# A change to a kernel

A Trainium2 kernel in Tile. Each change is traced through the code before it is run; then its result is given, and at the end why.

## The inputs

From the reference program:

~~~python
D_MODEL = 2048
BATCH = 1
SEQ = 256
DEPTH = 1
HEAD_DIM = 128
SB_HEADS = 6
SB_BLOCK = 128
DIL_GROUPS = ((128, 1), (512, 4), (2048, 16))
DIL_HEADS_PER_GROUP = 2
DIL_HEADS = DIL_HEADS_PER_GROUP * len(DIL_GROUPS)
GLA_HEADS = 4
GLA_DK = 128
GLA_DV = 256
GLA_GATE_RANK = 16
GLA_GATE_TAU = 16.0
GLA_CHUNK = 64
N_BRANCH = 3
D_FF = -(-8 * D_MODEL // (3 * 256)) * 256
N_MOD = 6
EPS = 1e-6
SB_W = SB_HEADS * HEAD_DIM
DIL_W = DIL_HEADS * HEAD_DIM
DIL_OUT_W = DIL_HEADS_PER_GROUP * HEAD_DIM
GLA_QK_W = GLA_HEADS * GLA_DK
GLA_V_W = GLA_HEADS * GLA_DV
IN_SPLITS = (SB_W, SB_W, SB_W, DIL_W, DIL_W, DIL_W, GLA_QK_W, GLA_QK_W, GLA_V_W, GLA_V_W, GLA_GATE_RANK, N_BRANCH * D_MODEL)
IN_WIDTH = sum(IN_SPLITS)
kernel_name = "hybrid_sb_dilated_gla_adaln_block"
_drawn_inputs = setup_inputs
def setup_inputs(seed: int = 0) -> dict:
    key = jax.random.key(seed)
    ks = jax.random.split(key, 20)
    L, D = DEPTH, D_MODEL
    def normal(k, shape, scale):
        return jax.random.normal(k, shape, jnp.float32) * scale
    return {
        "x": normal(ks[0], (BATCH, SEQ, D), 1.0),
        "c": normal(ks[1], (BATCH, D), 1.0),
        "w_ada": normal(ks[2], (L, D, N_MOD * D), 0.5 * D ** -0.5),
        "b_ada": normal(ks[3], (L, N_MOD * D), 0.02),
        "norm1_gain": 1.0 + normal(ks[4], (L, D), 0.02),
        "norm2_gain": 1.0 + normal(ks[5], (L, D), 0.02),
        "w_in": normal(ks[6], (L, D, IN_WIDTH), D ** -0.5),
        "sb_q_gain": 1.0 + normal(ks[7], (L, HEAD_DIM), 0.02),
        "sb_k_gain": 1.0 + normal(ks[8], (L, HEAD_DIM), 0.02),
        "dil_q_gain": 1.0 + normal(ks[9], (L, HEAD_DIM), 0.02),
        "dil_k_gain": 1.0 + normal(ks[10], (L, HEAD_DIM), 0.02),
        "w_gla_a": normal(ks[11], (L, GLA_GATE_RANK, GLA_QK_W), GLA_GATE_RANK ** -0.5),
        "b_gla_a": normal(ks[12], (L, GLA_QK_W), 0.02),
        "gla_out_gain": 1.0 + normal(ks[13], (L, GLA_DV), 0.02),
        "w_br_sb": normal(ks[14], (L, SB_W, D), SB_W ** -0.5),
        "w_br_dil": normal(ks[15], (L, DIL_OUT_W, D), DIL_OUT_W ** -0.5),
        "w_br_gla": normal(ks[16], (L, GLA_V_W, D), GLA_V_W ** -0.5),
        "w_out": normal(ks[17], (L, D, D), D ** -0.5),
        "w_ffn_in": normal(ks[18], (L, D, 2 * D_FF), D ** -0.5),
        "w_ffn_out": normal(ks[19], (L, D_FF, D), D_FF ** -0.5),
    }
def setup_inputs(seed=0):
    import zlib
    import numpy as np
    out = dict(_drawn_inputs(seed))
    spreads = {}
    factors = {'norm1_gain': 8.0,
     'norm2_gain': 8.0,
     'sb_q_gain': 28.673,
     'sb_k_gain': 30.827,
     'dil_q_gain': 8.0,
     'dil_k_gain': 8.0,
     'w_gla_a': 2.965,
     'b_gla_a': 41.957,
     'gla_out_gain': 8.0}
    for name, (base, spread) in spreads.items():
        noise = np.random.default_rng([zlib.crc32(name.encode()), seed]).standard_normal(out[name].shape)
        drawn = base * np.exp(spread * noise) if base else spread * noise
        out[name] = __import__('jax').numpy.asarray(drawn.astype(out[name].dtype))
    for name, factor in factors.items():
        out[name] = (out[name] * factor).astype(out[name].dtype)
    return out
~~~

## The kernel

This version passes the check below. Parts that the changes do not touch are left out, as marked.

~~~python
from contextlib import ExitStack, contextmanager, nullcontext
import numpy as np
import concourse.bass as bass
import concourse.tile as tile
from concourse import mybir
from concourse.masks import make_identity
from concourse._compat import with_exitstack
F32 = mybir.dt.float32
F32R = mybir.dt.float32r
U8 = mybir.dt.uint8
AF = mybir.ActivationFunctionType
ALU = mybir.AluOpType
AX = mybir.AxisListType
P = 128
T = 256
NT = T // P
D = 2048
KC = D // P
DFF = 5632
NB = 512
EPS = 1e-6
COL_A = 7680
COL_G = 7696
N_SB = 6
N_DIL = 6
N_GLA = 4
SEG_SHIFT1, SEG_SCALE1, SEG_GATE1, SEG_SHIFT2, SEG_SCALE2, SEG_GATE2 = range(6)
RATE_IN, RATE_MID, RATE_FFN = 0.8, 0.6, 0.4
DEFER = 4
AHEAD = 4000
WARM = (22, 43, 10, 3)
FIN = 13
GROUPS = ((0, 3), (3, 7), (7, 11), (11, 16))
PIECES = ((0, 3), (3, 4), (7, 4), (11, 2), (13, 3))
GLA_LEVELS = (1, 2, 4, 8, 16, 32, 64)
NFF = 11
RANK = 16
# ... lines 38 to 58 left out
def trunk(ctx: ExitStack, tc: tile.TileContext, I, out):
    nc = tc.nc
    const = ctx.enter_context(tc.tile_pool(name="const", bufs=1))
    slot = ctx.enter_context(tc.tile_pool(name="slot", bufs=1))
    wp = ctx.enter_context(tc.tile_pool(name="wp", bufs=4))
    sp = ctx.enter_context(tc.tile_pool(name="sp", bufs=3))
    psa = ctx.enter_context(tc.tile_pool(name="psa", bufs=4, space=bass.MemoryType.PSUM))
    psm = ctx.enter_context(tc.tile_pool(name="psm", bufs=4, space=bass.MemoryType.PSUM))
    far = ctx.enter_context(tc.tile_pool(name="far", bufs=1, space=bass.MemoryType.DRAM))
    uid = [0]
    def nm(base):
        uid[0] += 1
        return f"{base}_{uid[0]}"
    def S(tag, shape, dtype=F32):
        return slot.tile(shape, dtype, tag=tag, name=nm(tag))
    def small(shape, dtype=F32, bufs=8):
        return sp.tile(shape, dtype, tag="tiny", name=nm("tiny"), bufs=bufs)
    def scr(shape, dtype=F32):
        return sp.tile(shape, dtype, tag="scr", name=nm("scr"))
    def acc_bank(shape=None):
        return psa.tile(shape or [P, NB], F32, tag="acc", name=nm("acc"))
    def misc_bank(shape):
        return psm.tile(shape, F32, tag="misc", name=nm("misc"))
    @contextmanager
    def prio(offset=AHEAD):
        with tc.high_priority(offset=offset):
            start = tc.cur_priority
            yield
            n = tc.cur_priority - start
        tc.cur_priority += n
    state = {"rate": 0.0}
    bg = []
    after = []
    later = []
    def tick(n):
        state["due"] = state.get("due", 0.0) + n
        while state["due"] >= 1.0:
            state["due"] -= 1.0
            for work in (bg, after):
                if work and next(work[0], "end") == "end":
                    work.pop(0)
    def flush():
        while bg or after:
            tick(1)
    def load_weights(src, k0, k1, b, w=NB, spare=(), ahead=True):
        parts = []
        step = (2 * NB) // w
        with prio() if ahead else nullcontext():
            for ka in range(k0, k1, step):
                n = min(step, k1 - ka)
                raw = raw_tile(src, ka, b, n)
                i = len(spare) - (k1 - ka)
                if i >= 0:
                    hi = S(spare[i], [P, step, w], F32R)
                    lo = S(spare[i + 1], [P, step, w], F32R)
                else:
                    hi, lo = halves_room()
                with tc.issue_after(state["casts_after"]) if "casts_after" in state else nullcontext():
                    halve(hi[:, :n, :], lo[:, :n, :], raw[:, :n, :])
                parts += [(hi[:, i, :], lo[:, i, :]) for i in range(n)]
        return parts
    rooms = {"extra": (), "n": 0}
    def raw_tile(src, ka, b, n=2):
        i = rooms["n"] % (4 + len(rooms["extra"]))
        rooms["n"] += 1
        if i < 4:
            raw = wp.tile([P, 2, NB], F32, tag="raw", name=nm("raw"))
        else:
            raw = S(rooms["extra"][i - 4], [P, 2, NB])
        nc.sync.dma_start(raw[:, :n, :], src[b][:, ka : ka + n, :])
        return raw
    def halves_room():
        return [wp.tile([P, 2, NB], F32R, tag=tag, name=nm(tag), bufs=4) for tag in ("whi", "wlo")]
    def halve(hi, lo, raw):
        nc.scalar.copy(hi, raw)
        state["split"] = in_order(lo, raw, hi.bitcast(F32), op=ALU.subtract)
    def in_order(*args, **kw):
        with tc.issue_after(state["split"].ins) if "ordered" in state else nullcontext():
            return nc.vector.tensor_tensor(*args, **kw)
    def mm3(ps, lh, ll, rh, rl, start, stop, seeded=False):
        nc.tensor.matmul(ps, lh, rh, start=start, stop=False, skip_group_check=seeded)
        nc.tensor.matmul(ps, lh, rl, start=False, stop=False, skip_group_check=seeded)
        state["mm"] = nc.tensor.matmul(ps, ll, rh, start=False, stop=stop, skip_group_check=seeded)
    def block(pss, act, src, k0, k1, b, base=0, w=None, tiles=range(NT), go_on=False, more=False, seeded=False, steps={}):
        if w is None:
            w = load_weights(src, k0, k1, b)
        for k in range(k0, k1):
            if (k - k0) % 2 == 0 and tiles[-1] == NT - 1:
                tick(state["rate"])
            if k - k0 == DEFER and later:
                with tc.issue_after(state["mm"].ins), prio():
                    later.pop()()
            if k in steps:
                with tc.issue_after(state["mm"].ins), prio(2 * AHEAD):
                    steps[k]()
            wh, wl = w[k - k0]
            for t in tiles:
                h, l = act(base + k, t)
                mm3(pss[t], h, l, wh, wl, k == k0 and not go_on, k == k1 - 1 and not more, seeded)
    def split_from_psum(hi, lo, ps):
        nc.scalar.copy(hi, ps)
        nc.vector.tensor_tensor(lo, ps, hi.bitcast(F32), op=ALU.subtract)
    ident = const.tile([P, P], F32, name="ident")
    make_identity(nc, ident)
    made = next(i for i in reversed(nc.cur_bb.bb.instructions) if i.engine == mybir.EngineType.Pool)
    eps_c = const.tile([P, 3], F32, name="eps_c")
    nc.vector.memset(eps_c[:, 2:3], 1.0)
    ones_r = const.tile([P, P], F32R, name="ones_r")
# ... lines 167 to 170 left out
    nc.scalar.preload_act_table_set("natural_log_exp_and_others")
    first = prio(40000)
    first.__enter__()
    def by_chunk(name):
        return I[name].rearrange("o (k p) -> (o k) p", p=P)
    crow = S("H7", [P, P])
    nc.sync.dma_start(crow[0:KC, :], by_chunk("c"))
    c_ps = misc_bank([P, KC])
    c_turn = nc.tensor.transpose(c_ps, crow[:KC, :], ident[:KC, :KC])
    csil = const.tile([P, KC], F32, name="csil")
# ... lines 181 to 184 left out
    nc.vector.tensor_mul(csil, ctmp, c_ps)
    first.__exit__(None, None, None)
    rows = S("H6", [P, P])
    brow = S("H5", [P, P])
    vec = const.tile([P, 58], F32, name="vec")
    bada = const.tile([P, 96], F32, name="bada")
# ... lines 191 to 205 left out
    def turn_vectors():
        cols_ps = misc_bank([P, 64])
        nc.tensor.transpose(cols_ps[:, :58], rows[:58, :], ident[:58, :58])
        nc.scalar.copy(vec, cols_ps[:, :58])
        bada_ps = misc_bank([P, 96])
        state["row_turn"] = nc.tensor.transpose(bada_ps, brow[:96, :], ident[:96, :96])
        nc.scalar.copy(bada, bada_ps)
    def rsqrt_parts(ss, inv_n, shape):
        v = small(shape)
        nc.vector.tensor_scalar(v, ss, inv_n, EPS, op0=ALU.mult, op1=ALU.add)
        y = small(shape)
        nc.scalar.activation(y, v, AF.Ln)
        nc.scalar.activation(y, y, AF.Exp, scale=-0.5)
        z = small(shape)
        nc.vector.scalar_tensor_tensor(z, y, y, v, op0=ALU.mult, op1=ALU.mult)
        nc.vector.tensor_scalar(z, z, -0.5, 1.5, op0=ALU.mult, op1=ALU.add)
        return y, z
    def rsqrt(ss, inv_n, shape):
        v = small(shape)
        nc.vector.tensor_scalar(v, ss, inv_n, EPS, op0=ALU.mult, op1=ALU.add)
        y = small(shape)
        nc.scalar.activation(y, v, AF.Ln)
        nc.scalar.activation(y, y, AF.Exp, scale=-0.5)
        z = small(shape)
        nc.vector.tensor_mul(z, y, y)
        nc.vector.tensor_mul(z, z, v)
        nc.vector.tensor_scalar(z, z, -0.5, 1.5, op0=ALU.mult, op1=ALU.add)
        nc.vector.tensor_mul(y, y, z)
        return y
    w_ada = I["ada_rest"]
    def ada_mac(acc, raw, k):
        c = csil[:, k : k + 1]
        if k == 0:
            nc.vector.tensor_scalar(acc, raw, c, None, op0=ALU.mult)
        else:
            nc.vector.scalar_tensor_tensor(acc, raw, c, acc, op0=ALU.mult, op1=ALU.add)
    ADA_TAGS = ("T4", "T5", "OS0", "OS1", "OS2", "OD")
    mod1 = const.tile([P, 2, KC], F32, name="mod1")
    def ada_group(k0, k1, tags=ADA_TAGS, between=None):
        n = k1 - k0
        sh, sc = mod1[:, 0, k0:k1], mod1[:, 1, k0:k1]
        count = 0
        pieces = -(-n // 4)
        for i in range(pieces):
            a = k0 + n * i // pieces
            m = k0 + n * (i + 1) // pieces - a
            w = m * P
            acc = S("ada", [P, 2, w])
            for k in range(KC):
                with prio():
                    raw = S(tags[count % len(tags)], [P, 2, w])
                    nc.sync.dma_start(raw, I[f"ada_{a}_{m}"][k])
                    with tc.issue_after(state["macs_after"]) if "macs_after" in state else nullcontext():
                        ada_mac(acc, raw, k)
                count += 1
                if k < KC - 1:
                    yield
            if between is not None:
                between()
            with prio():
                c = slice(a - k0, a - k0 + m)
                sums = small([P, 2, m])
                for j in range(2):
                    turned_sums(sums[:, j, :], acc[:, j, :])
                finish_columns(sums[:, 0, :], sh[:, c], SEG_SHIFT1, a)
                finish_columns(sums[:, 1, :], sc[:, c], SEG_SCALE1, a, ROW_N1)
            yield
        gains[GROUPS.index((k0, k1))] = (sh, sc)
    def column_sum(ps, acc):
        return nc.tensor.matmul(ps, acc, ones[:, 0:1], start=True, stop=True)
    def turned_sums(dst, acc, behind=None):
        n = dst.shape[1]
        ps = misc_bank([P, n, P])
        for i in range(n):
            with tc.issue_after(behind) if behind is not None else nullcontext():
                nc.tensor.transpose(ps[:, i, :], acc[:, i * P : (i + 1) * P], ident)
        nc.vector.reduce_sum(dst, ps, axis=AX.X)
    def finish_columns(ps, dst, seg, k0, gain_row=None):
        n = dst.shape[1]
        o = seg * KC + k0
        nc.vector.tensor_tensor(dst, ps, bada[:, o : o + n], op=ALU.add)
        if gain_row is not None:
            g = vec[:, gain_row + k0 : gain_row + k0 + n]
            state["finish"] = nc.vector.scalar_tensor_tensor(dst, dst, 1.0, g, op0=ALU.add, op1=ALU.mult)
    ring = {"tags": ("AR0", "AR1"), "n": 0}
    def araw(shape, dtype=F32):
        ring["n"] += 1
        return S(ring["tags"][ring["n"] % len(ring["tags"])], shape, dtype)
    macs = []
    def mac():
        acc, j, k, raw, done = macs.pop(0)
        with tc.issue_after(state["split"].ins):
            ada_mac(acc[j], raw, k)
        if done is not None:
            after.append(done)
    def ada_segment_steps(acc, seg, done):
        for k in range(KC):
            for j in range(2):
                while len(macs) >= len(ring["tags"]):
                    mac()
                raw = araw([P, 2 * NB])
                c0 = (seg - 2) * D + j * 2 * NB
                with prio():
                    nc.sync.dma_start(raw, w_ada[k * P : (k + 1) * P, c0 : c0 + 2 * NB])
                macs.append((acc, j, k, raw, done if (k, j) == (KC - 1, 1) else None))
                yield
    def last_macs():
        while macs:
            mac()
            yield
    xT = [S(f"T{j}", [P, 4, T]) for j in range(4)]
    xin = [S(f"A{9 + j}", [P, 2, NB]) for j in range(4)]
    def load_x():
        for t in range(NT):
            for hf in range(2):
                nc.sync.dma_start(
                    xin[2 * t + hf].rearrange("p a b -> p (a b)"),
                    I["x"][t * P : (t + 1) * P, hf * 2 * NB : (hf + 1) * 2 * NB],
                )
    def norm1():
        act = nc.scalar.activation
        part = small([P, 2, NT])
        for t in range(NT):
            for hf in range(2):
                junk = S(f"H{t}", [P, 2, NB])
                act(junk, xin[2 * t + hf], AF.Square, accum_out=part[:, hf, t : t + 1])
        v, y, z, r = (small([P, NT]) for _ in range(4))
        col = lambda a, t: a[:, t : t + 1]
        for t in range(NT):
            act(col(v, t), part[:, 0, t : t + 1], AF.Identity, bias=part[:, 1, t : t + 1])
# ... lines 336 to 353 left out
    def keep_warm(n):
        ps = acc_bank()
        for _ in range(n):
            state["warm"] = nc.tensor.matmul(ps, ones_r, wide, start=True, stop=True)
    wide = S("H2", [P, NB], F32R)
    nc.vector.tensor_copy(wide, ones[:, 0:1].to_broadcast([P, NB]))
    hT = ([S(f"H{j}", [P, 4, T], F32R) for j in range(4)], [S(f"H{4 + j}", [P, 4, T], F32R) for j in range(4)])
    def make_h(k, sh, sc, early=False):
        src = xT[k // 4][:, k % 4, :]
        hf = scr([P, T])
        hi = hT[0][k // 4][:, k % 4, :]
        done = nc.scalar.activation(hi, src, AF.Identity, bias=sh, scale=sc)
        state.setdefault("h_first", done)
        state["h_hi"] = done
        if early:
            nc.vector.tensor_scalar(hf, src, sc, sh, op0=ALU.mult, op1=ALU.add)
        else:
            nc.scalar.activation(hf, src, AF.Identity, bias=sh, scale=sc)
        state["h_lo"] = nc.vector.tensor_tensor(hT[1][k // 4][:, k % 4, :], hf, hi.bitcast(F32), op=ALU.subtract)
    def h_at(k, t):
        c = slice(t * P, (t + 1) * P)
        return hT[0][k // 4][:, k % 4, c], hT[1][k // 4][:, k % 4, c]
    w_in = I["w_in"]
    A = [None] * 13
# ... lines 378 to 380 left out
    LAST = len(GROUPS) - 1
    def proj_block(g, b, w=None, carry=False):
        k0, k1 = GROUPS[g]
        go_on = bool(carried)
        pss = carried.pop() if go_on else [acc_bank() for _ in range(NT)]
        seeded = g == LAST and not go_on
# ... lines 387 to 391 left out
        block(pss, h_at, w_in, k0, k1, b, w=w, go_on=go_on, more=carry, seeded=seeded)
# ... lines 393 to 405 left out
    def h_group(g):
        k0, k1 = GROUPS[g]
        sh, sc = gains[g]
        for k in range(k0, k1):
            make_h(k, sh[:, k - k0 : k - k0 + 1], sc[:, k - k0 : k - k0 + 1], g == 0)
    early = []
    def first_group():
        k0, n = GROUPS[0]
        w = n * P
        tags = tuple(f"A{j}" for j in range(9)) + ADA_TAGS
        raws = []
        def load(ks):
            for k in ks:
                raw = S(tags[k % len(tags)], [P, 2, w])
                nc.sync.dma_start(raw, I[f"ada_{k0}_{n}"][k])
                raws.append(raw)
        load(range(0, 3))
        early.extend(load_weights(w_in, 0, 2, orders[0][0], ahead=False))
# ... lines 424 to 441 left out
        def last_mac(q):
            return ada_mac(acc[:, :, chunk(q)], raws[KC - 1][:, :, chunk(q)], KC - 1)
# ... lines 444 to 477 left out
    qg_sb = const.tile([P, 2], F32, name="qgains")
# ... lines 479 to 492 left out
        for _ in nxt:
# ... lines 494 to 510 left out
    def head(c, t):
        return A[c // 4][:, t, (c % 4) * P : (c % 4 + 1) * P]
    def head2(c):
        return A[c // 4][:, :, (c % 4) * P : (c % 4 + 1) * P]
    def heads(b):
        return A[b].rearrange("p t (h d) -> p t h d", d=P)
# ... lines 517 to 519 left out
        places, o = [], 0
        for b, h0, h1, _ in parts:
# ... lines 522 to 530 left out
        for (b, h0, h1, _), c in zip(parts, places):
# ... lines 532 to 536 left out
    def qk_turn(parts, behind=None):
        for b, h0, h1, gain in parts:
            for h in range(h0, h1, 2):
                ps = misc_bank([P, NT, 2, P])
                for t in range(NT):
                    for i in range(2):
                        with tc.issue_after(behind) if behind is not None else nullcontext():
                            nc.tensor.transpose(ps[:, t, i, :], heads(b)[:, t, h + i, :], ident)
                nc.scalar.activation(heads(b)[:, :, h : h + 2, :], ps, AF.Copy, scale=gain(h))
# ... lines 546 to 552 left out
        hi = [o[:, 0] for o in os_]
        lo = [o[:, 1] for o in os_]
        qk_turn(sb_parts, state["mm"].ins)
        both = causal.unsqueeze(1).to_broadcast([P, 2, P])
        def on_diagonal(x):
            d = x.rearrange("p (b c) -> p b c", c=P)[:, 0:3:2, :]
            nc.vector.tensor_mul(d, d, both)
# ... lines 560 to 591 left out
        raw = scr([P, KC, RANK])
# ... lines 593 to 596 left out
        ps = misc_bank([P, T])
# ... lines 598 to 644 left out
        def at(x, h, t):
            return x[:, h * T + t * P : h * T + (t + 1) * P]
        def scatter_diagonal():
            for t in range(NT):
                ps = misc_bank([P, N_GLA, P])
                for h in range(N_GLA):
                    nc.tensor.matmul(ps[:, h, :], at(kT, h, t), at(qT, h, t), start=True, stop=True)
                nc.vector.copy_predicated(
                    sc_same[:, t * N_GLA : (t + 1) * N_GLA, :],
                    lvl[:, len(GLA_LEVELS), :].unsqueeze(1).to_broadcast([P, N_GLA, P]), ps
                )
# ... lines 656 to 694 left out
        def vh(h, t):
            return A[11 + h // 2][:, t, (h % 2) * T : (h % 2 + 1) * T]
# ... lines 697 to 717 left out
    def dilated():
        qk_turn(dil_parts, state["mm"].ins)
        prob = [S(f"T{j}", [P, 2, W3]) for j in range(3)]
        mx = const.tile([P, NT, N_DIL], F32, name="dmax")
        sm = const.tile([P, NT, N_DIL], F32, name="dsum")
# ... lines 723 to 741 left out
        G = lambda x, g: x[:, :, 2 * g : 2 * g + 2]
# ... lines 743 to 752 left out
    def mixture_rows(prob, sm, lse, den, spans):
        G = lambda x, g: x[:, :, 2 * g : 2 * g + 2]
        coef = const.tile([P, NT, N_DIL], F32, name="dcoef")
        for g in range(3):
            nc.vector.tensor_mul(G(coef, g), G(sm, g), den)
        nc.vector.reciprocal(coef, coef)
        nc.vector.tensor_mul(coef, coef, lse)
        for h in range(N_DIL):
            p = prob[h // 2][:, h % 2, :]
            for t, (a, b) in enumerate(spans):
                nc.vector.tensor_scalar(p[:, a:b], p[:, a:b], coef[:, t, h : h + 1], None, op0=ALU.mult)
# ... lines 764 to 782 left out
    def columns(seg, acc):
        for _ in range(4):
            yield
        v = const.tile([P, KC], F32, name=nm("mod2"))
        for i in range(0, KC, 4):
            turned_sums(v[:, i : i + 4], acc[:, i * P : (i + 4) * P], state["mm"].ins)
            yield
        finish_columns(v, v, seg, 0, ROW_N2 if seg == SEG_SCALE2 else None)
        mod2[seg] = v
    def rows_of(name, seg, acc):
# ... lines 793 to 798 left out
        for _ in range(4):
            yield
        for q in quarters:
            ps = misc_bank([P, NB])
            for c in (slice(0, T), slice(T, NB)):
                hl = S("T6", [P, 2, T], F32R)
                hi, lo = hl[:, 0, :], hl[:, 1, :]
                nc.scalar.copy(hi, q[:, c])
                nc.vector.tensor_tensor(lo, q[:, c], hi.bitcast(F32), op=ALU.subtract)
                yield
                yield
                with tc.issue_after(state["mm"].ins):
                    nc.tensor.matmul(ps[:, c], ones_r, hi, start=True, stop=False)
                    nc.tensor.matmul(ps[:, c], ones_r, lo, start=False, stop=True)
            nc.scalar.copy(q, ps)
            yield
        state[name] = quarters
    def halves(acc):
        return [acc[:, : 2 * NB], acc[:, 2 * NB :]]
    def background():
        for seg in (SEG_SHIFT2, SEG_GATE1, SEG_SCALE2):
            if seg == SEG_GATE1:
                acc = [S(f"T{4 + j}", [P, 2 * NB]) for j in range(2)]
                yield from ada_segment_steps(acc, seg, rows_of("gate1", seg, acc))
            else:
                acc = S("ada", [P, D])
                yield from ada_segment_steps(halves(acc), seg, columns(seg, acc))
        yield from last_macs()
    bg.append(background())
    for b in range(0, 3):
# ... lines 829 to 839 left out
    state["rate"] = RATE_MID
    ring["tags"] = ("AR0", "AR1", "KC", "OD")
    rr = []
    for j in range(2):
        pss = [acc_bank() for _ in range(NT)]
        block(pss, h_at, w_in, 0, KC, 13 + j)
        r = S(f"A{j}", [P, NT, NB])
        with prio():
            for t in range(NT):
                nc.scalar.copy(r[:, t, :], pss[t])
        rr.append(r)
        if j == 0:
            groups = dilated()
    gtags = (("A2", "A3", "A4"), ("A7", "A8", "T0"))
    gates = {}
    def gate_block(n, br):
        pss = [acc_bank() for _ in range(NT)]
        block(pss, h_at, w_in, 0, KC, 15 + 4 * br + n)
        g = S(gtags[n % 2][br], [P, NT, NB])
        with prio():
            for t in range(NT):
                if n == 0:
                    nc.scalar.copy(g[:, t, :], pss[t])
                else:
                    nc.scalar.activation(g[:, t, :], pss[t], AF.Sigmoid)
        gates[n, br] = g
    gate_block(0, 0)
    mixture_rows(*groups)
    gate_block(0, 1)
    ring["tags"] = ("AR0", "AR1", "KC", "KD")
    od = mixture(groups[0])
    gate_block(0, 2)
# ... lines 872 to 874 left out
    for j in range(2):
# ... lines 876 to 878 left out
        for t in range(NT):
            o = og[t].rearrange("p h d -> p (h d)")[:, j * NB : (j + 1) * NB]
            nc.vector.tensor_mul(o, o, sg[:, t, :])
    gtag = (("A11", "A12"), ("A5", "A6"))
    for j in range(2):
        hi = S(gtag[0][j], [P, 4, T], F32R)
        lo = S(gtag[1][j], [P, 4, T], F32R)
        for t in range(NT):
            o = og[t].rearrange("p h d -> p (h d)")
            ps = misc_bank([P, 4, P])
            for i in range(4):
                c = 4 * j + i
                nc.tensor.transpose(ps[:, i, :], o[:, c * P : (c + 1) * P], ident)
            for par in range(2):
                gcol = vec[:, ROW_GG + par : ROW_GG + par + 1]
                src = ps[:, par:4:2, :]
                dh = hi[:, par:4:2, t * P : (t + 1) * P]
                dl = lo[:, par:4:2, t * P : (t + 1) * P]
                nc.scalar.activation(dh, src, AF.Copy, scale=gcol)
                nc.vector.scalar_tensor_tensor(dl, src, gcol, dh.bitcast(F32), op0=ALU.mult, op1=ALU.subtract)
        ogT[0].append(hi)
        ogT[1].append(lo)
    def sb_at(k, t):
        c = slice(t * P, (t + 1) * P)
        return sb_hi[k // 2][:, k % 2, c], sb_lo[k // 2][:, k % 2, c]
    def dil_at(k, t):
        c = slice(t * P, (t + 1) * P)
        return od[:, 0, k, c], od[:, 1, k, c]
    def gla_at(k, t):
        c = slice(t * P, (t + 1) * P)
        return ogT[0][k // 4][:, k % 4, c], ogT[1][k // 4][:, k % 4, c]
    ytags = (("A9", "A10"), ("A0", "A1"), ("T1", "T2"), ("A5", "A6"))
    yT = []
    def transpose_split(src, hi, lo, t):
        ps = misc_bank([P, 4, P])
        for i in range(4):
            nc.tensor.transpose(ps[:, i, :], src[:, i * P : (i + 1) * P], ident)
        c = slice(t * P, (t + 1) * P)
        split_from_psum(hi[:, :, c], lo[:, :, c], ps)
    def y_block(n):
        y = S("T3", [P, NT, NB])
        for br, (src, kc, act) in enumerate(
            ((I["w_br_sb"], 6, sb_at), (I["w_br_dil"], 2, dil_at), (I["w_br_gla"], 8, gla_at))
        ):
            pss = [misc_bank([P, NB]) if br == 1 else acc_bank() for _ in range(NT)]
            block(pss, act, src, 0, kc, n)
            with prio():
                for t in range(NT):
                    g = gates[n, br][:, t, :]
# ... lines 928 to 932 left out
        hi = S(ytags[n][0], [P, 4, T], F32R)
        lo = S(ytags[n][1], [P, 4, T], F32R)
        def turn():
            for t in range(NT):
                transpose_split(y[:, t, :], hi, lo, t)
# ... lines 938 to 950 left out
    def y_at(k, t):
        c = slice(t * P, (t + 1) * P)
        return yT[k // 4][0][:, k % 4, c], yT[k // 4][1][:, k % 4, c]
    while "gate1" not in state:
# ... lines 955 to 957 left out
    x2ss = const.tile([P, NT, 4], F32, name="x2ss")
    def residual(n, t, ps):
        xr = x2[n][:, t, :]
        tmp = scr([P, NB])
        nc.vector.tensor_mul(tmp, gate1[n], ps)
        nc.vector.tensor_add(xr, xr, tmp)
        junk = scr([P, NB])
        nc.scalar.activation(junk, xr, AF.Square, accum_out=x2ss[:, t, n : n + 1])
        nc.sync.dma_start(x2_far[:, n, t], xr)
    x2_far = far.tile([P, 4, NT, NB], F32, name="x2_far")
    def turn_x2(n, t):
        ps = misc_bank([P, 4, P])
        for i in range(4):
            nc.tensor.transpose(ps[:, i, :], x2[n][:, t, i * P : (i + 1) * P], ident)
        return ps
    def keep_turned(n):
        for t in range(NT):
            nc.scalar.copy(turned[n][:, :, t * P : (t + 1) * P], turn_x2(n, t))
    def norm2_steps(t):
        ss = small([P, 1])
        nc.vector.reduce_sum(ss, x2ss[:, t, :], axis=AX.X)
        r, r2 = rsqrt_parts(ss, 1.0 / D, [P, 1])
        diag = scr([P, P])
        nc.vector.tensor_scalar(diag, ident, r, r2, op0=ALU.mult, op1=ALU.mult)
        c = slice(t * P, (t + 1) * P)
        got = {}
        def turn():
            got["last"] = turn_x2(3, t)
        def norm():
            ps = misc_bank([P, P])
            nc.tensor.matmul(ps, ones, diag, start=True, stop=True)
            rows = scr([P, P])
            nc.scalar.copy(rows, ps)
            for j in range(KC // 4):
                xs, hf = scr([P, 4, P]), scr([P, 4, P])
                src = turned[j][:, :, c] if j < 3 else got["last"]
                nc.vector.tensor_tensor(xs, src, rows.unsqueeze(1).to_broadcast([P, 4, P]), op=ALU.mult)
                for i in range(4):
                    k = 4 * j + i
                    if i % 2:
                        nc.vector.tensor_scalar(
                            hf[:, i, :], xs[:, i, :], sc2[:, k : k + 1], sh2[:, k : k + 1], op0=ALU.mult, op1=ALU.add
                        )
                    else:
                        nc.scalar.activation(
                            hf[:, i, :], xs[:, i, :], AF.Identity, bias=sh2[:, k : k + 1], scale=sc2[:, k : k + 1]
                        )
                hi = h2[0][j][:, :, c]
                nc.scalar.copy(hi, hf)
                nc.vector.tensor_tensor(h2[1][j][:, :, c], hf, hi.bitcast(F32), op=ALU.subtract)
        return {4: turn, 9: norm}
    h2 = ([S(f"H{j}", [P, 4, T], F32R) for j in range(4)], [S(f"H{4 + j}", [P, 4, T], F32R) for j in range(4)])
    turned = [S(f"A{13 + n}", [P, 4, T]) for n in range(3)]
    for n in range(4):
        xr = S(("A2", "A3", "A4", "A8")[n], [P, NT, NB])
        nc.sync.dma_start(xr, I["x"][:, n * NB : (n + 1) * NB].rearrange("(t p) c -> p t c", p=P))
        x2.append(xr)
    for n in range(3):
        pss = [acc_bank() for _ in range(NT)]
        block(pss, y_at, I["w_out"], 0, KC, n)
        with prio():
            for t in range(NT):
                residual(n, t, pss[t])
        later.append(lambda n=n: keep_turned(n))
    w = load_weights(I["w_out"], 0, KC, 3, spare=("T0", "T3", "OS0", "OS1", "OS2", "OD", "A7", "A11"))
    flush()
    sh2, sc2 = mod2[SEG_SHIFT2], mod2[SEG_SCALE2]
    steps = {8: later.pop()}
    for t in range(NT):
        ps = acc_bank()
        block({t: ps}, y_at, None, 0, KC, 0, w=w, tiles=(t,), steps=steps)
        with prio(2 * AHEAD):
            residual(3, t, ps)
            steps = norm2_steps(t)
    def h2_at(k, t):
        c = slice(t * P, (t + 1) * P)
        return h2[0][k // 4][:, k % 4, c], h2[1][k // 4][:, k % 4, c]
    ftags = ["A0", "A1", "A5", "A6", "A7", "A9", "A10", "A11", "A12", "T0", "T1", "T2", "T3", "T4", "T5",
             "OS0", "OS1", "OS2", "OD", "KD", "H0", "H1"]
    w_ff = I["w_ffn_in"]
    def gate2_bg():
        acc = halves(S("ada", [P, D]))
        yield from ada_segment_steps(acc, SEG_GATE2, rows_of("gate2", SEG_GATE2, acc))
        yield from last_macs()
    state["rate"] = RATE_FFN
    ring["tags"] = ("AR0", "AR1", "KC")
    act = []
    act_sums = []
    LATE = {8: ("KC", "AR0"), 9: ("AR1", "A15")}
    def left_sums(tags, scratch, xh, xl):
        hi, lo = (S(tag, [P, 4, 2, P], F32R) for tag in tags)
        full, raw = S(scratch[0], [P, 4, T]), S(scratch[1], [P, 4, 2, P])
        nc.vector.tensor_tensor(full, xh.bitcast(F32), xl.bitcast(F32), op=ALU.add)
        (a0, a1), (b0, b1) = ([full[:, c : c + 2, t * P : (t + 1) * P] for t in range(NT)] for c in (0, 2))
        nc.vector.tensor_tensor(raw[:, 0], a1, b1, op=ALU.add)
        nc.vector.tensor_tensor(raw[:, 1], raw[:, 0], a0, op=ALU.subtract)
        nc.vector.tensor_tensor(raw[:, 2], a0, a1, op=ALU.subtract)
        nc.vector.tensor_tensor(raw[:, 3], b0, raw[:, 1], op=ALU.subtract)
        nc.scalar.copy(hi, raw)
        nc.vector.tensor_tensor(lo, raw, hi.bitcast(F32), op=ALU.subtract)
        return hi, lo
    def paired(act, sums, places, src, b0, b1, p0, p1, k1):
        (c11, c21), (c12, c22) = p0, p1
        n = len(sums)
        side, held = misc_bank([P, NB]), scr([P, NB])
        def halved(raw):
            hi, lo = halves_room()
            halve(hi, lo, raw)
            return hi, lo
        def differ(x, y, tag=None, into=None):
            d = S(tag, [P, 2, NB]) if into is None else into
            state["split"] = in_order(d, x, y, op=ALU.subtract)
            return d
        with prio():
            raws = {(c, b, g): raw_tile(src, 4 * g + c, b) for c, b in ((0, b0), (0, b1), (2, b1), (2, b0)) for g in range(n)}
            raws = [[raws[c, b, g] for c in (0, 2) for b in (b0, b1)] for g in range(n)]
            t1 = [differ(r[1], r[0], p[0]) for p, r in zip(places, raws)]
            t2 = [differ(r[3], t, p[1]) for p, r, t in zip(places, raws, t1)]
            first = [halved(r[0]) for r in raws] + [halved(t) for t in t1]
            t3 = [differ(r[3], r[1], p[0]) for p, r in zip(places, raws)]
            first += [halved(t) for t in t2] + [halved(r[2]) for r in raws] + [halved(t) for t in t3]
        rest = []
        for q in range(2 * n):
            g, k = q % n, 4 * n + 2 * q
            if q < n:
                with prio():
                    differ(raws[g][2], t2[g], into=t2[g])
            w = load_weights(src, k, k + 2, b0)
            with prio():
                rest.append((w, halved(raws[g][3] if q < n else t2[g])))
        def add(dst):
            with prio(2 * AHEAD):
                nc.vector.tensor_tensor(dst, c21, held, op=ALU.add)
        def times(ps, left, right, g, start=False):
            hi, lo = right
            for i in range(2):
                h, l = left(g, i)
                mm3(ps, h, l, hi[:, i, :], lo[:, i, :], start and i == 0, i == 1, seeded=True)
        def product(ps, left, start=False):
            for g in range(n):
                times(ps, left, first.pop(0), g, start and g == 0)
        total = lambda q: lambda g, i: (sums[g][0][:, q, i, :], sums[g][1][:, q, i, :])
        part = lambda c, t: lambda g, i: act(4 * g + c + i, t)
        product(c11, part(0, 0), True)
        with prio(2 * AHEAD):
            nc.scalar.copy(c21, c11)
        product(side, total(0), True)
        with prio(2 * AHEAD):
            nc.scalar.copy(held, side)
        product(c21, total(1))
        add(c12)
        product(c11, part(2, 0))
        product(c21, total(2))
        add(c22)
        for q, (w, right) in enumerate(rest):
            k = 4 * n + 2 * q
            block(p0, act, None, k, k + 2, 0, w=w, go_on=True, more=True, seeded=True)
            if q < n:
                times(c12, total(3), right, q)
            else:
                times(c21, part(2, 1), right, q - n)
        block(p0, act, src, 8 * n, k1, b0, go_on=True, seeded=True)
    for i in range(NFF):
        pg = [acc_bank() for _ in range(NT)]
        if i == 0:
            w = load_weights(w_ff, 0, KC, 0, spare=("A12", "KD", "A9", "A10", "A0", "A1", "T1", "T2"))
            for t in range(NT):
                block(pg, h2_at, None, 0, KC, 0, w=w, tiles=(t,), steps=steps if t == 0 else {})
            bg.append(gate2_bg())
            pu = [acc_bank() for _ in range(NT)]
        else:
            pu = [acc_bank() for _ in range(NT)]
            state["rate"] = (2 if i < 7 else 4) * RATE_FFN
            paired(h2_at, h2_sums, [("A13", "A14")], w_ff, i, NFF + i, pg, pu, KC)
            state["rate"] = 0.0
            if i in LATE:
                assert not macs
                with prio():
                    act_sums.append(left_sums(LATE[i], ("A13", "A14"), *act[i - min(LATE)]))
        sgs = []
        with prio():
            for t in range(NT):
                sg = scr([P, NB])
                nc.scalar.activation(sg, pg[t], AF.Silu)
                sgs.append(sg)
        if i == 0:
            block(pu, h2_at, w_ff, 0, KC, NFF)
            h2_sums = [left_sums(("A2", "A3"), ("A13", "A14"), h2[0][0], h2[1][0])]
            rooms["extra"] = ("A4", "A8")
            state["ordered"] = True
        else:
            block(pu, h2_at, w_ff, 4, KC, NFF + i, go_on=True, seeded=True)
        hi = S(ftags[2 * i], [P, 4, T], F32R)
        lo = S(ftags[2 * i + 1], [P, 4, T], F32R)
        with prio():
            for t in range(NT):
                nc.vector.tensor_mul(sgs[t], sgs[t], pu[t])
        def turn(sgs=sgs, hi=hi, lo=lo):
            for t in range(NT):
                transpose_split(sgs[t], hi, lo, t)
        later.append(turn)
        act.append((hi, lo))
    x2 = []
    for n in range(4):
        xr = S(f"H{4 + n}", [P, NT, NB])
        nc.sync.dma_start(xr, x2_far[:, n])
        x2.append(xr)
    def act_at(k, t):
        c = slice(t * P, (t + 1) * P)
        return act[k // 4][0][:, k % 4, c], act[k // 4][1][:, k % 4, c]
    LASTK, LASTC = 4, NB // 2
    def add_out(n, t, ps, a=0, end=NB, base=0, store=True):
        tmp = scr([P, end - a])
        nc.vector.tensor_mul(tmp, gate2[n][:, a:end], ps[:, a - base : end - base])
        xr = x2[n][:, t, a:end]
        nc.vector.tensor_add(xr, xr, tmp)
        if store:
            nc.sync.dma_start(out[t * P : (t + 1) * P, n * NB + a : n * NB + end], xr)
    KF = 4 * NFF
    CUT = KF - 14
    w_fo = I["w_ffn_out"]
    K0 = 4 * len(act_sums)
    for n in range(4):
        if n % 2 == 0:
            rooms["extra"] = ("A4", "A8", "H2", "H3")[: 2 + n]
            both = [[acc_bank() for _ in range(NT)] for _ in range(2)]
            paired(act_at, act_sums, [("A13", "A14"), ("A2", "A3")], w_fo, n, n + 1, *both, KF)
        pss = both[n % 2]
        if n == 3:
            rooms["extra"] = ()
            block(pss, act_at, w_fo, K0, CUT, n, more=True, go_on=True, seeded=True)
            w = load_weights(w_fo, CUT, KF, n, spare=("H2", "H3", "H4", "H5", "A2", "A3"))
            block(pss, act_at, None, CUT, KF, 0, w=w, tiles=(0,), go_on=True, seeded=True)
            with prio():
                add_out(n, 0, pss[0])
            block(pss, act_at, None, CUT, KF - LASTK, 0, w=w, tiles=(1,), go_on=True, more=True, seeded=True)
            side = acc_bank()
            for cols, ps in ((slice(0, NB - LASTC), pss[1][:, : NB - LASTC]), (slice(NB - LASTC, NB), side[:, :LASTC])):
                for k in range(KF - LASTK, KF):
                    wh, wl = w[k - CUT]
                    h, l = act_at(k, 1)
                    mm3(ps, h, l, wh[:, cols], wl[:, cols], k == KF - LASTK and cols.start > 0, k == KF - 1, seeded=True)
                if cols.start == 0:
                    add_out(n, 1, pss[1], end=NB - LASTC)
                    add_out(n, 1, pss[1], NB - LASTC, store=False)
            add_out(n, 1, side, NB - LASTC, base=NB - LASTC)
        else:
            if n == 1:
                block(pss, act_at, w_fo, K0, KF, n, go_on=True, seeded=True)
            if n == 0:
                flush()
                gate2 = state["gate2"]
                with prio():
                    for t in range(NT):
                        add_out(n, t, pss[t])
                continue
            kept = S("H4", [P, NT, NB])
            with prio():
                for t in range(NT):
                    nc.scalar.copy(kept[:, t, :], pss[t])
            for t in range(NT):
                add_out(n, t, kept[:, t, :])
_INS = ["x", "c", "b_ada", "norm1_gain", "norm2_gain", "sb_q_gain", "sb_k_gain", "dil_q_gain", "dil_k_gain", "w_gla_a",
        "b_gla_a", "gla_out_gain"]
def in_blocks(w, starts):
    k = w.shape[0] // P
    return np.stack([w[:, c : c + NB].reshape(k, P, NB).transpose(1, 0, 2) for c in starts])
def laid_out(w):
    blocks = lambda a: range(0, a.shape[1], NB)
    gates = [COL_G + NB * i for i in range(12)]
    out = {"w_in": in_blocks(w["w_in"], [NB * i for i in range(15)] + gates)}
    out["in_a"] = w["w_in"][:, COL_A : COL_A + RANK].reshape(KC, P, RANK).transpose(1, 0, 2)
    for name in ("w_br_sb", "w_br_dil", "w_br_gla", "w_out", "w_ffn_in", "w_ffn_out"):
        out[name] = in_blocks(w[name], blocks(w[name]))
    ada = w["w_ada"][:, : 2 * D].reshape(KC, P, 2, KC, P)
    for a, m in PIECES:
        out[f"ada_{a}_{m}"] = ada[:, :, :, a : a + m].reshape(KC, P, 2, m * P)
    out["ada_rest"] = w["w_ada"][:, 2 * D :]
    return {name: np.ascontiguousarray(a) for name, a in out.items()}
def kernel(**inputs):
    import concourse.bacc as _bacc
    from concourse.bass_utils import run_bass_kernel_spmd as _run
    nc = _bacc.Bacc("TRN2", target_bir_lowering=False, num_devices=1, dynamic_dma_scratch_size=4096)
    arrays, aps = {}, {}
    for name in _INS:
# ... lines 1243 to 1248 left out
    for name, a in arrays.items():
        aps[name] = nc.dram_tensor(name, a.shape, mybir.dt.from_np(a.dtype), kind="ExternalInput").ap()
    out = nc.dram_tensor("out", (T, D), F32, kind="ExternalOutput").ap()
# ... lines 1252 to 1256 left out
~~~

## The check

Each version is built for the chip and then run in the instruction-level simulator with its race detector on. The run must end, and the outputs must be finite and agree with the reference within bounds. A version can fail by a data race, a semaphore race, a deadlock, NaN or inf, wrong values, a read of memory that it has not written, or a refusal by the build. The simulator fills memory that was never written with NaN and refuses most reads of bytes that still belong to an earlier tile. Tile gives a tile its slot at its first write; tiles of one tag take their slots in the order in which the code first writes them, while other ready work may be reordered; a deadlock over slots is found when the kernel is built.

## Change 1, to the kernel above

~~~diff
--- before.py
+++ after.py
@@ -100,7 +100,7 @@
     def flush():
         while bg or after:
             tick(1)
-    def load_weights(src, k0, k1, b, w=NB, spare=(), ahead=True):
+    def load_weights(src, k0, k1, b, w=NB, spare=(), ahead=True, front=()):
         parts = []
         step = (2 * NB) // w
         with prio() if ahead else nullcontext():
@@ -108,7 +108,9 @@
                 n = min(step, k1 - ka)
                 raw = raw_tile(src, ka, b, n)
                 i = len(spare) - (k1 - ka)
-                if i >= 0:
+                if ka - k0 < len(front):
+                    hi, lo = (S(tag, [P, step, w], F32R) for tag in front[ka - k0 : ka - k0 + 2])
+                elif i >= 0:
                     hi = S(spare[i], [P, step, w], F32R)
                     lo = S(spare[i + 1], [P, step, w], F32R)
                 else:
@@ -1021,13 +1023,15 @@
         later.append(lambda n=n: keep_turned(n))
     w = load_weights(I["w_out"], 0, KC, 3, spare=("T0", "T3", "OS0", "OS1", "OS2", "OD", "A7", "A11"))
     flush()
+    rooms["extra"] = ("KC",)
     sh2, sc2 = mod2[SEG_SHIFT2], mod2[SEG_SCALE2]
     steps = {8: later.pop()}
     for t in range(NT):
         ps = acc_bank()
         block({t: ps}, y_at, None, 0, KC, 0, w=w, tiles=(t,), steps=steps)
+        with prio(3 * AHEAD):
+            residual(3, t, ps)
         with prio(2 * AHEAD):
-            residual(3, t, ps)
             steps = norm2_steps(t)
     def h2_at(k, t):
         c = slice(t * P, (t + 1) * P)
@@ -1042,7 +1046,13 @@
     state["rate"] = RATE_FFN
     ring["tags"] = ("AR0", "AR1", "KC")
     act = []
+    def act_at(k, t):
+        c = slice(t * P, (t + 1) * P)
+        return act[k // 4][0][:, k % 4, c], act[k // 4][1][:, k % 4, c]
     act_sums = []
+    KF = 4 * NFF
+    w_fo = I["w_ffn_out"]
+    PLACES = [("A13", "A14"), ("A2", "A3")]
     LATE = {8: ("KC", "AR0"), 9: ("AR1", "A15")}
     def left_sums(tags, scratch, xh, xl):
         hi, lo = (S(tag, [P, 4, 2, P], F32R) for tag in tags)
@@ -1056,10 +1066,9 @@
         nc.scalar.copy(hi, raw)
         nc.vector.tensor_tensor(lo, raw, hi.bitcast(F32), op=ALU.subtract)
         return hi, lo
-    def paired(act, sums, places, src, b0, b1, p0, p1, k1):
-        (c11, c21), (c12, c22) = p0, p1
-        n = len(sums)
-        side, held = misc_bank([P, NB]), scr([P, NB])
+    def paired(act, sums, places, src, b0, b1, k1):
+        n = len(places)
+        p0 = c11, c21 = [acc_bank() for _ in range(NT)]
         def halved(raw):
             hi, lo = halves_room()
             halve(hi, lo, raw)
@@ -1071,9 +1080,27 @@
         with prio():
             raws = {(c, b, g): raw_tile(src, 4 * g + c, b) for c, b in ((0, b0), (0, b1), (2, b1), (2, b0)) for g in range(n)}
             raws = [[raws[c, b, g] for c in (0, 2) for b in (b0, b1)] for g in range(n)]
+            first = [halved(r[0]) for r in raws]
             t1 = [differ(r[1], r[0], p[0]) for p, r in zip(places, raws)]
             t2 = [differ(r[3], t, p[1]) for p, r, t in zip(places, raws, t1)]
-            first = [halved(r[0]) for r in raws] + [halved(t) for t in t1]
+        def times(ps, left, right, g, start=False):
+            hi, lo = right
+            for i in range(2):
+                h, l = left(g, i)
+                mm3(ps, h, l, hi[:, i, :], lo[:, i, :], start and i == 0, i == 1, seeded=True)
+        def product(ps, left, start=False):
+            for g in range(n):
+                times(ps, left, first.pop(0), g, start and g == 0)
+        total = lambda q: lambda g, i: (sums[g][0][:, q, i, :], sums[g][1][:, q, i, :])
+        part = lambda c, t: lambda g, i: act(4 * g + c + i, t)
+        product(c11, part(0, 0), True)
+        with prio(2 * AHEAD):
+            nc.scalar.copy(c21, c11)
+        yield
+        p1 = c12, c22 = [acc_bank() for _ in range(NT)]
+        side, held = misc_bank([P, NB]), scr([P, NB])
+        with prio():
+            first += [halved(t) for t in t1]
             t3 = [differ(r[3], r[1], p[0]) for p, r in zip(places, raws)]
             first += [halved(t) for t in t2] + [halved(r[2]) for r in raws] + [halved(t) for t in t3]
         rest = []
@@ -1088,19 +1115,6 @@
         def add(dst):
             with prio(2 * AHEAD):
                 nc.vector.tensor_tensor(dst, c21, held, op=ALU.add)
-        def times(ps, left, right, g, start=False):
-            hi, lo = right
-            for i in range(2):
-                h, l = left(g, i)
-                mm3(ps, h, l, hi[:, i, :], lo[:, i, :], start and i == 0, i == 1, seeded=True)
-        def product(ps, left, start=False):
-            for g in range(n):
-                times(ps, left, first.pop(0), g, start and g == 0)
-        total = lambda q: lambda g, i: (sums[g][0][:, q, i, :], sums[g][1][:, q, i, :])
-        part = lambda c, t: lambda g, i: act(4 * g + c + i, t)
-        product(c11, part(0, 0), True)
-        with prio(2 * AHEAD):
-            nc.scalar.copy(c21, c11)
         product(side, total(0), True)
         with prio(2 * AHEAD):
             nc.scalar.copy(held, side)
@@ -1117,18 +1131,22 @@
             else:
                 times(c21, part(2, 1), right, q - n)
         block(p0, act, src, 8 * n, k1, b0, go_on=True, seeded=True)
+        yield p0, p1
+    def start_next(*args):
+        work = paired(*args)
+        next(work)
+        return work
     for i in range(NFF):
-        pg = [acc_bank() for _ in range(NT)]
         if i == 0:
-            w = load_weights(w_ff, 0, KC, 0, spare=("A12", "KD", "A9", "A10", "A0", "A1", "T1", "T2"))
+            pg = [acc_bank() for _ in range(NT)]
+            w = load_weights(w_ff, 0, KC, 0, front=("A12", "KD", "AR0", "AR1"), spare=("A9", "A10", "A0", "A1"))
             for t in range(NT):
                 block(pg, h2_at, None, 0, KC, 0, w=w, tiles=(t,), steps=steps if t == 0 else {})
             bg.append(gate2_bg())
             pu = [acc_bank() for _ in range(NT)]
         else:
-            pu = [acc_bank() for _ in range(NT)]
             state["rate"] = (2 if i < 7 else 4) * RATE_FFN
-            paired(h2_at, h2_sums, [("A13", "A14")], w_ff, i, NFF + i, pg, pu, KC)
+            pg, pu = next(work)
             state["rate"] = 0.0
             if i in LATE:
                 assert not macs
@@ -1141,12 +1159,18 @@
                 nc.scalar.activation(sg, pg[t], AF.Silu)
                 sgs.append(sg)
         if i == 0:
-            block(pu, h2_at, w_ff, 0, KC, NFF)
+            block(pu, h2_at, w_ff, 0, KC - 2, NFF, more=True)
             h2_sums = [left_sums(("A2", "A3"), ("A13", "A14"), h2[0][0], h2[1][0])]
             rooms["extra"] = ("A4", "A8")
             state["ordered"] = True
         else:
-            block(pu, h2_at, w_ff, 4, KC, NFF + i, go_on=True, seeded=True)
+            block(pu, h2_at, w_ff, 4, KC - 2, NFF + i, go_on=True, more=True, seeded=True)
+        w = load_weights(w_ff, KC - 2, KC, NFF + i)
+        if i < NFF - 1:
+            work = start_next(h2_at, h2_sums, [("A13", "A14")], w_ff, i + 1, NFF + i + 1, KC)
+        else:
+            work = start_next(act_at, act_sums, PLACES, w_fo, 0, 1, KF)
+        block(pu, h2_at, None, KC - 2, KC, 0, w=w, go_on=True, seeded=i > 0)
         hi = S(ftags[2 * i], [P, 4, T], F32R)
         lo = S(ftags[2 * i + 1], [P, 4, T], F32R)
         with prio():
@@ -1162,9 +1186,6 @@
         xr = S(f"H{4 + n}", [P, NT, NB])
         nc.sync.dma_start(xr, x2_far[:, n])
         x2.append(xr)
-    def act_at(k, t):
-        c = slice(t * P, (t + 1) * P)
-        return act[k // 4][0][:, k % 4, c], act[k // 4][1][:, k % 4, c]
     LASTK, LASTC = 4, NB // 2
     def add_out(n, t, ps, a=0, end=NB, base=0, store=True):
         tmp = scr([P, end - a])
@@ -1173,15 +1194,11 @@
         nc.vector.tensor_add(xr, xr, tmp)
         if store:
             nc.sync.dma_start(out[t * P : (t + 1) * P, n * NB + a : n * NB + end], xr)
-    KF = 4 * NFF
     CUT = KF - 14
-    w_fo = I["w_ffn_out"]
     K0 = 4 * len(act_sums)
     for n in range(4):
         if n % 2 == 0:
-            rooms["extra"] = ("A4", "A8", "H2", "H3")[: 2 + n]
-            both = [[acc_bank() for _ in range(NT)] for _ in range(2)]
-            paired(act_at, act_sums, [("A13", "A14"), ("A2", "A3")], w_fo, n, n + 1, *both, KF)
+            both = next(work)
         pss = both[n % 2]
         if n == 3:
             rooms["extra"] = ()
@@ -1203,7 +1220,11 @@
             add_out(n, 1, side, NB - LASTC, base=NB - LASTC)
         else:
             if n == 1:
-                block(pss, act_at, w_fo, K0, KF, n, go_on=True, seeded=True)
+                block(pss, act_at, w_fo, K0, KF - 2, n, go_on=True, more=True, seeded=True)
+                w = load_weights(w_fo, KF - 2, KF, n)
+                rooms["extra"] = ("A4", "A8", "H2", "H3")
+                work = start_next(act_at, act_sums, PLACES, w_fo, 2, 3, KF)
+                block(pss, act_at, None, KF - 2, KF, 0, w=w, go_on=True, seeded=True)
             if n == 0:
                 flush()
                 gate2 = state["gate2"]
~~~

### Trace

1. Hunks in order.
 - `load_weights` gains `front`: the first weight pairs go to named `slot` tags.
 - After `flush()`, `rooms["extra"] = ("KC",)`. `residual(3, t, ps)` moves to `prio(3 * AHEAD)`.
 - `act_at`, `KF` and `w_fo` move up, and `PLACES` is new.
 - `paired` becomes a generator that makes its own `acc` banks: c11, c21 before the first `yield`, c12, c22 and `side`, `held` after it. `halved(r[0])` moves ahead of t1, t2.
 - `start_next` runs the first half.
 - At i = 0, weights use `front=("A12", "KD", "AR0", "AR1")` and four spare tags.
 - The `pu` block is cut at KC-2, with the next pair's first half placed before its last two k.
 - The output loop takes `next(work)`. At n = 1 it is cut at KF-2 and starts the pair 2, 3.

2. `front` by hand, k0=0, k1=16, step=2. ka=0: 0<4 gives A12, KD. ka=2: 2<4 gives AR0, AR1. ka=4: 4<4 fails and i = 4-12 = -8, so `halves_room()`. The same holds for ka=6, 8, 10. ka=12: i=0, A9, A10. ka=14: i=2, A0, A1. That is four whi/wlo pairs held across both t passes, against `bufs=4`. Calls without `front` test 0<0, false. Tiles are [P,2,512] F32R, 4 KiB, the same as the ring's [P, 2*NB] F32. No space is added.

3. Are AR0, AR1 and KC free there? They hold ring raws of the background. `flush()` drains `bg`, whose last act is `last_macs`, so every mac reading them precedes these writes in code. `bg.append(gate2_bg())` comes after both t passes, so no araw is requested between the weights' writes and reads.

4. Can raw KC and araw KC cross at i = 0? With one extra, every fifth raw goes to KC. `block(pu, ..., 0, KC - 2, NFF, more=True)` calls `load_weights` at its head, so all seven raws and their halves are written before the first tick emits an araw. Later KC tiles therefore wait on those readers. `rooms["extra"]` becomes A4, A8 before `load_weights(w_ff, KC - 2, KC, ...)`; A4 and A8 held x2[2] and x2[3], last read by the residual stores and the turn and norm steps emitted in i = 0's t=0 pass.

5. Generator mechanics. `start_next` advances to the bare `yield`; `pg, pu = next(work)` runs on to `yield p0, p1`. No `with` spans a yield, so priority is not left shifted. `p0 = c11, c21 = [...]` binds the list and its members. Names used after the yield (`side`, `held`, c12, c22) are bound before `add` and the products run. The index b1 = NFF+i+1 reaches 21, the last of 22 blocks.

6. `first` order. Before: r0, t1, t2, r2, t3. Now r0 alone, popped n times by `product(c11, part(0, 0), True)`, then t1, t2, r2, t3. The pops for side, c21, c11, c21 get t1, t2, r2, t3: unchanged. t3 overwrites the p[0] tag only after `first += [halved(t) for t in t1]`. A13 and A14 hold t1, t2 across the yield; does `left_sums`, which uses them as scratch, fall between? At i = 8, 9 it is emitted after `next(work)` has finished one pair and before `start_next` begins the next. At i = 0 it also precedes `start_next`.

7. PSUM, `psa` bufs=4. At i: pg two, pu two. `start_next` wants c11 and c21 while pu still accumulates. Both pg banks are released by the two Silu reads, emitted earlier. c12 and c22 first appear at `add`, after the next `next(work)`, and pu's last readers, `nc.vector.tensor_mul(sgs[t], sgs[t], pu[t])`, precede that in code. Four banks suffice, and the first-write order c11, c21, c12, c22 agrees with release order.

8. Seeds. c21 is seeded by `nc.scalar.copy(c21, c11)`, then matmuls run with start=False. The Trainium skill's PSUM page says engine writes leave has_written alone and matmuls add where it is set. Every `acc` bank has carried full [P,512] matmul groups before, pg of the previous trip included; c11's start=True clears only its own bank. c12 and c22 inherit banks from pu groups, also full width. The seeds are added to.

9. Split pu group. First part `more=True`, stop False; second part has `go_on=True`, so start False, over k=14, 15 with `w[k - k0]` indices 0, 1. c11's start in between is in a different tile and bank. The k range 4..14 plus 14..16 (0..14 at i = 0) covers the old range once.

10. Deadlock question: does the chain in `in_order` need something behind it? Order: w(14,15) halves, r0, t1, t2, then after the yield t1's halves and onward. Whi use before the yield for n=1 is w14 and r0: two of four. For n=2 it is w, r0g0, r0g1: three of four. The first of the later halves wait for the c11 product and the pu tail, both already emitted. The `sgs` multiply is outside the chain, so it can issue when pu completes.

11. Raw slots at i = 10: extra is A4, A8, six slots for eight raws. Raws 7 and 8 (r2) need r0's slots, freed by halved(r0) and t1. t1, t2 need only raws 1 to 6, so the loads progress. A2, A3 as places wait on `h2_sums`, last used in the second half for i = 10, already emitted. For pair 2, 3 extra is four, eight slots; H2 and H3 held h2, read last by the i = 10 pu tail.

12. `scr`, bufs=3: `held` plus two sgs. The turn of the previous sgs is popped at k=12 in `block(p0, act, src, 8 * n, k1, ...)` (k=20 for n=2), before the new Silu writes. The new two-k blocks never reach DEFER=4, and no `later` entry is lost: `block(pu, 4, 14)` sees an empty list. `held` is first written after the yield, as before relative to sgs. The raised priority of `residual` leaves its place in scr's code order alone.

13. `assert not macs` at i = 8: ticks at i = 0 in the pu block were 8, now 7+1; later trips keep theirs, since the first half contains no `block` and the pu blocks run at rate 0. The mac count is unchanged. t2 needs DMAs and A13, A14, none of which waits on a mac.

14. Output loop. At i = 10 `act_sums` has two entries, and `part(0, 0)` reads act[0], act[1], both turned. act[10] is turned at k=20 of n = 0's second half and read from k=40. At n = 1, p0 of the first pair is read by n = 0's `add_out` before `start_next` takes those banks; p1 is copied to `kept` before c12, c22 of the second pair. K0=8, KF=44: 8..42 and 42..44.

15. `first_group`, `rows_of`, `y_block` and other bodies are partly left out, but their tiles on these tags are read before the tail. The riskiest new access is c11 and c21 written while pu accumulates; the Silu reads emitted before `start_next` release exactly those two banks. No fault surfaced; a pass is forecast, with slot order as the residual risk.

Verdict before the run: it passes the check (chance of passing: 85 in 100).

### Result

The version passed the check. It also gave the right result on a Trainium2 chip.

## Why change 1 passed

A near version deadlocked:

~~~text
DeadlockException: Deadlock detected!
Tile H3_2638_12457 (needed by I-12458, InstDMACopy from kernel.py::130) is waiting for a slot of tag 'H3' of pool 'slot' (bufs=1); all of that tag's slots are held by H3_1487_6955.
Tile H7_2485_11646 (needed by I-11647, InstDMACopy from kernel.py::1186) is waiting for a slot of tag 'H7' of pool 'slot' (bufs=1); all of that tag's slots are held by H7_1491_6959.
Tile raw_2471_11593 (needed by I-11594, InstDMACopy from kernel.py::130) is waiting for a slot of tag 'raw' of pool 'wp' (bufs=4); all of that tag's slots are held by raw_2465_11581, raw_2466_11583, raw_2467_11585, raw_2468_11587.
[cut]
~~~

From that version to this one:

~~~diff
--- before.py
+++ after.py
@@ -1082,4 +1082,6 @@
             raws = [[raws[c, b, g] for c in (0, 2) for b in (b0, b1)] for g in range(n)]
             first = [halved(r[0]) for r in raws]
+            t1 = [differ(r[1], r[0], p[0]) for p, r in zip(places, raws)]
+            t2 = [differ(r[3], t, p[1]) for p, r, t in zip(places, raws, t1)]
         def times(ps, left, right, g, start=False):
             hi, lo = right
@@ -1099,6 +1101,4 @@
         side, held = misc_bank([P, NB]), scr([P, NB])
         with prio():
-            t1 = [differ(r[1], r[0], p[0]) for p, r in zip(places, raws)]
-            t2 = [differ(r[3], t, p[1]) for p, r, t in zip(places, raws, t1)]
             first += [halved(t) for t in t1]
             t3 = [differ(r[3], r[1], p[0]) for p, r in zip(places, raws)]
@@ -1166,9 +1166,10 @@
         else:
             block(pu, h2_at, w_ff, 4, KC - 2, NFF + i, go_on=True, more=True, seeded=True)
+        w = load_weights(w_ff, KC - 2, KC, NFF + i)
         if i < NFF - 1:
             work = start_next(h2_at, h2_sums, [("A13", "A14")], w_ff, i + 1, NFF + i + 1, KC)
         else:
             work = start_next(act_at, act_sums, PLACES, w_fo, 0, 1, KF)
-        block(pu, h2_at, w_ff, KC - 2, KC, NFF + i, go_on=True, seeded=True)
+        block(pu, h2_at, None, KC - 2, KC, 0, w=w, go_on=True, seeded=i > 0)
         hi = S(ftags[2 * i], [P, 4, T], F32R)
         lo = S(ftags[2 * i + 1], [P, 4, T], F32R)
@@ -1221,7 +1222,8 @@
             if n == 1:
                 block(pss, act_at, w_fo, K0, KF - 2, n, go_on=True, more=True, seeded=True)
+                w = load_weights(w_fo, KF - 2, KF, n)
                 rooms["extra"] = ("A4", "A8", "H2", "H3")
                 work = start_next(act_at, act_sums, PLACES, w_fo, 2, 3, KF)
-                block(pss, act_at, w_fo, KF - 2, KF, n, go_on=True, seeded=True)
+                block(pss, act_at, None, KF - 2, KF, 0, w=w, go_on=True, seeded=True)
             if n == 0:
                 flush()
~~~

The tightest place is the first half of the pair started at i = 10. There n = 2, so eight raws are requested, while `rooms["extra"] = ("A4", "A8")` gives six slots. The seventh and eighth, r2, need the slots of r0, whose two readers are `halved(r[0])` and `t1`. Both now stand before the `yield`. The pu tail's raw comes earlier still, through `w = load_weights(w_ff, KC - 2, KC, NFF + i)`.

The near version had t1 and t2 after the `yield` and loaded the tail inside `block(pu, h2_at, w_ff, KC - 2, KC, ...)`, after `start_next`. `in_order` then put t1 behind the tail's subtraction. That subtraction needed a raw tile queued in tag `raw` behind r2, and r2 needed the slot t1 would free: a cycle.

The name counter fits: raw_2465 to raw_2468 are r0 and r1 of both groups, raw_2471 is the first r2, the tail's raw is number 2477, and the H4 to H7 loads end at H7_2485. H7 (h2's low half) and H3 (its high half) stay held because the tail's matmuls cannot run. With n = 1, four raws and the tail's one fit six slots, so earlier trips were not caught.

The rule, that one tag's tiles are first written in code order, is Tile's as the task states it; the NoSync chain is in the code.

The trace in hindsight. The forecast was right. Step 11 decided it, with step 10: it counts six slots for eight raws and names `halved(r0)` and t1 as what frees them; step 10 puts the tail's halves first in the chain.

False: step 4, "the turn and norm steps emitted in i = 0's t=0 pass": x2[2] in A4 is turned by `steps = {8: later.pop()}` in the last w_out block, and `norm` reads `turned` and `got`, not x2. False: step 11, "H2 and H3 held h2, read last by the i = 10 pu tail": k = 14, 15 read H3; H2 is last read at k = 11 in the block before.

Step 15 rests on left-out bodies for earlier tag readers; the pass settles that doubt for the check.

To carry over. When work of a later stage is started early, count the rotating load slots its first half requests, and check that the readers freeing them come before any load, queued behind those requests, that the ordered Vector chain must pass first.
